# A change to a kernel

A Trainium2 kernel in raw Bass. Each change is traced through the code before it is run; then its result is given, and at the end why.

## The inputs

From the reference program:

~~~python
D_MODEL = 1024
BATCH = 1
SEQ = 128
DEPTH = 1
DEC_BATCH = 1
DEC_SEQ = 2048
PAST_LEN = 256
GRID_W = 64
MIX_WIDTH = D_MODEL
POOL_WINDOWS = (2, 4, 8, 16)
POOL_WIDTH = MIX_WIDTH // 4
POOL_GROUP = POOL_WIDTH // len(POOL_WINDOWS)
ATTN_WIDTH = MIX_WIDTH - POOL_WIDTH
N_HEADS = 6
HEAD_DIM = ATTN_WIDTH // (2 * N_HEADS)
V_DIM = 2 * HEAD_DIM
IN_WIDTH = POOL_WIDTH + 3 * ATTN_WIDTH
N_EXPERTS = 16
CAPACITY_FACTOR = 2
D_EXPERT = D_MODEL
ROPE_BASE = 10000.0
EPS = 1e-6
Q_BLOCK = 128
kernel_name = "hybrid_pool_diffattn_ec_moe_diffusion_step"
_drawn_inputs = setup_inputs
def setup_inputs(seed: int = 0) -> dict:
    key = jax.random.key(seed)
    ks = jax.random.split(key, 32)
    f32 = jnp.float32
    nrm = lambda k, shape, s: jax.random.normal(k, shape, f32) * s
    D = D_MODEL
    return {
        "x_prompt": nrm(ks[0], (BATCH, SEQ, D), 1.0),
        "x_sample": nrm(ks[1], (DEC_BATCH, DEC_SEQ, D), 1.0),
        "cache_k": nrm(ks[2], (DEC_BATCH, DEPTH, PAST_LEN, N_HEADS, 2, HEAD_DIM), 1.0),
        "cache_v": nrm(ks[3], (DEC_BATCH, DEPTH, PAST_LEN, N_HEADS, V_DIM), 1.0),
        "c": nrm(ks[4], (DEC_BATCH, D), 1.0),
        "c_ctx": nrm(ks[5], (D,), 1.0),
        "norm1_g": 1.0 + nrm(ks[6], (DEPTH, D), 0.02),
        "norm2_g": 1.0 + nrm(ks[7], (DEPTH, D), 0.02),
        "w_ada": nrm(ks[8], (DEPTH, D, 6 * D), 0.5 * D ** -0.5),
        "b_ada": nrm(ks[9], (DEPTH, 6 * D), 0.02),
        "w_in": nrm(ks[10], (DEPTH, D, IN_WIDTH), D ** -0.5),
        "q_norm_g": 1.0 + nrm(ks[11], (DEPTH, HEAD_DIM), 0.02),
        "k_norm_g": 1.0 + nrm(ks[12], (DEPTH, HEAD_DIM), 0.02),
        "lambda_q1": nrm(ks[13], (DEPTH, HEAD_DIM), 0.1),
        "lambda_k1": nrm(ks[14], (DEPTH, HEAD_DIM), 0.1),
        "lambda_q2": nrm(ks[15], (DEPTH, HEAD_DIM), 0.1),
        "lambda_k2": nrm(ks[16], (DEPTH, HEAD_DIM), 0.1),
        "subln_g": 1.0 + nrm(ks[17], (DEPTH, V_DIM), 0.02),
        "w_pool": nrm(ks[18], (DEPTH, len(POOL_WINDOWS), POOL_GROUP, POOL_GROUP), POOL_GROUP ** -0.5),
        "pool_scale": 1.0 + nrm(ks[19], (DEPTH, POOL_WIDTH), 0.1),
        "w_out": nrm(ks[20], (DEPTH, MIX_WIDTH, D), MIX_WIDTH ** -0.5),
        "w_router": nrm(ks[21], (DEPTH, D, N_EXPERTS), D ** -0.5),
        "w_gate": nrm(ks[22], (DEPTH, N_EXPERTS, D, D_EXPERT), D ** -0.5),
        "w_up": nrm(ks[23], (DEPTH, N_EXPERTS, D, D_EXPERT), D ** -0.5),
        "w_down": nrm(ks[24], (DEPTH, N_EXPERTS, D_EXPERT, D), D_EXPERT ** -0.5),
    }
def setup_inputs(seed=0):
    import zlib
    import numpy as np
    out = dict(_drawn_inputs(seed))
    spreads = {}
    factors = {'cache_k': 6.348,
     'cache_v': 5.296,
     'norm1_g': 2.875,
     'norm2_g': 8.0,
     'q_norm_g': 8.0,
     'k_norm_g': 3.16,
     'lambda_q1': 8.0,
     'lambda_k1': 8.0,
     'lambda_q2': 8.0,
     'lambda_k2': 8.0,
     'subln_g': 8.0,
     'pool_scale': 4.328}
    for name, (base, spread) in spreads.items():
        noise = np.random.default_rng([zlib.crc32(name.encode()), seed]).standard_normal(out[name].shape)
        drawn = base * np.exp(spread * noise) if base else spread * noise
        out[name] = __import__('jax').numpy.asarray(drawn.astype(out[name].dtype))
    for name, factor in factors.items():
        out[name] = (out[name] * factor).astype(out[name].dtype)
    return out
~~~

## The kernel

This version passes the check below. Parts that the changes do not touch are left out, as marked.

~~~python
from contextlib import ExitStack
import numpy as np
import concourse.bass as bass
from concourse import mybir
F32 = mybir.dt.float32
F32R = mybir.dt.float32r
BF16 = mybir.dt.bfloat16
U32 = mybir.dt.uint32
ALU = mybir.AluOpType
ACT = mybir.ActivationFunctionType
AX = mybir.AxisListType.X
P = 128
D = 1024
KD = D // P
T = 2048
TP = 128
NS = T // P
NT = NS + 1
PAST = 256
NPAST = PAST // P
H = 6
# ... lines 22 to 24 left out
KEYS = PAST + T
GRID_W = 64
EPS = 1e-6
LAMBDA_INIT = 0.2
NE = 16
CAP = 2 * T // NE
CAPP = 2 * TP // NE
SLOTS = CAPP + CAP
# ... lines 33 to 42 left out
def stage_condition(nc, g, io):
# ... lines 44 to 47 left out
    with ExitStack() as ctx:
        def sb(name, shape, dt=F32):
            return ctx.enter_context(nc.sbuf_tensor(name, shape, dt))
# ... lines 51 to 69 left out
        ps_t = ctx.enter_context(nc.psum_tensor("a_ps_t", [P, 4, 512], F32))
        ps_p = ctx.enter_context(nc.psum_tensor("a_ps_p", [P, 2, 512], F32))
        ps_m = ctx.enter_context(nc.psum_tensor("a_ps_m", [P, 512], F32))
        ps_ab = ctx.enter_context(nc.psum_tensor("a_ps_ab", [P, 512], F32))
# ... lines 74 to 141 left out
        def _(act):
# ... lines 143 to 154 left out
            nc.scalar.copy(wp[:, 0], wp_raw[:]).then_inc(wp_hi, 1)
            for q, (n0, nt) in enumerate(GROUPS):
# ... lines 157 to 165 left out
                for fc in range(2):
# ... lines 167 to 169 left out
                    nc.scalar.copy(dst, ps_p[:, fc, 0:nt * P]).then_inc(p_done, 1)
        @block.vector
        def _(dve):
            dve.wait_ge(c_in, 32)
            nc.vector.tensor_copy(cT[:], c_raw[:].rearrange("p b k -> p k b")).then_inc(c_packed, 1)
            def mod_rows(s):
# ... lines 176 to 178 left out
                nc.vector.tensor_tensor(mod[:, 512 * s:512 * s + 512], ps_m[0:2, :], mod[:, 512 * s:512 * s + 512],
                                        ALU.add).then_inc(mod_done, 1)
            def means(q):
                n0, nt = GROUPS[q]
                dve.wait_ge(ss_done, n0 + nt)
                nc.vector.tensor_scalar(ms[:, n0:n0 + nt], ss[:, n0:n0 + nt], 1.0 / D, EPS, ALU.mult,
                                        ALU.add).then_inc(ms_done, 1)
            def scale_x(q):
                n0, nt = GROUPS[q]
                dve.wait_ge(rinv_done, q + 1)
                for n in range(n0, n0 + nt):
                    nc.vector.tensor_scalar(xt[:, n % 8, :], xt[:, n % 8, :], rinv[:, n:n + 1], None,
                                            ALU.mult).then_inc(xn_done, 1)
# ... lines 192 to 199 left out
            nc.vector.scalar_tensor_tensor(g1row[:], mod[:, D:2 * D], 1.0, g1row[:], ALU.add,
                                           ALU.mult).then_inc(a1_done, 1)
# ... lines 202 to 206 left out
            for q, (n0, nt) in enumerate(GROUPS):
# ... lines 208 to 214 left out
                for k in range(KD):
# ... lines 216 to 218 left out
                    nc.vector.tensor_scalar(h32[:, k % 2, 0:w], ps_t[:, k % 4, 0:w], ab[:, 0, k, b:b + 1],
                                            ab[:, 1, k, b:b + 1], ALU.mult, ALU.add).then_inc(h32_done, 1)
# ... lines 221 to 230 left out
        def _(pe):
            def ada(s):
# ... lines 233 to 235 left out
                for k in range(KD):
                    mm = nc.tensor.matmul(ps_m[0:2, :], scT[:, k, :], slab[:, s % 2, k, :], start=(k == 0),
                                          stop=(k == KD - 1))
                mm.then_inc(slab_used, 1)
# ... lines 240 to 244 left out
            for v, rows in enumerate((g1row, mod)):
                for k in range(KD):
                    o = 2 * (KD * v + k)
                    mm = nc.tensor.matmul(ps_ab[:, o:o + 2], rows[:, k * P:k * P + P], g.ident[0:2, 0:2],
                                          start=True, stop=True)
            mm.then_inc(ab_ready, 1)
            for q, (n0, nt) in enumerate(GROUPS):
                w = nt * P
                pe.wait_ge(xn_done, n0 + nt)
                for k in range(KD):
                    if KD * q + k >= 4:
                        pe.wait_ge(h32_done, KD * q + k - 3)
                    for j in range(nt):
                        mm = nc.tensor.transpose(ps_t[:, k % 4, j * P:j * P + P],
                                                 xt[:, (n0 + j) % 8, k * P:k * P + P], g.ident[:])
                    mm.then_inc(xT_ready, 1)
# ... lines 261 to 265 left out
                for fc in range(2):
                    if q:
                        pe.wait_ge(p_done, 2 * (q - 1) + fc + 1)
                    for k in range(KD):
                        for a, b in ((0, 0), (0, 1), (1, 0)):
                            mm = nc.tensor.matmul(ps_p[:, fc, 0:w], wp[:, a, k, fc * P:fc * P + P],
                                                  hg[:, q % 2, 0:nt, b, k, :], start=(k == 0 and a + b == 0),
                                                  stop=(k == KD - 1 and a == 1))
                    mm.then_inc(p_ready, 1)
                if q < 4:
                    ada(FIRST + 2 * q + 1)
def stage_pool(nc, g, io):
# ... lines 278 to 280 left out
    with ExitStack() as ctx:
        def sb(name, shape, dt=F32):
            return ctx.enter_context(nc.sbuf_tensor(name, shape, dt))
# ... lines 284 to 293 left out
        cat = sb("cat_p", [P, 2, 4, 2, P], F32R)
# ... lines 295 to 301 left out
        cat_saved = [sem("p_cat_saved0"), sem("p_cat_saved1")]
# ... lines 303 to 309 left out
        def _(sp):
# ... lines 311 to 325 left out
            for n, (q, fc) in enumerate(JOBS):
                sp.wait_ge(cat_lo, n + 1)
                nt = 4 if q < 4 else 1
                sp.dma_start(g.cat[4 * q:4 * q + nt, :, fc].rearrange("t p l c -> p t l c"),
                             cat[:, n % 2, 0:nt].bitcast(F32)).then_inc(cat_saved[n % 2], 16)
# ... lines 331 to 336 left out
        def _(dve):
# ... lines 338 to 343 left out
            for src, out, n in ((g.pT, pooled, T), (g.pTp, pooled_p, TP)):
                e = n + 2 * PAD
                for fc in range(2):
# ... lines 347 to 352 left out
                    else:
                        linked(nc.vector.tensor_tensor(sums[:, 1, 2:e - 1], sums[:, 0, 1:e - 2], sums[:, 0, 3:e],
                                                       ALU.add))
                        linked(nc.vector.tensor_tensor(sums[:, 2, 4:e - 3], sums[:, 1, 2:e - 5], sums[:, 1, 6:e - 1],
                                                       ALU.add))
                        linked(nc.vector.tensor_tensor(sums[64:P, 0, 8:e - 8], sums[64:P, 2, 4:e - 12],
                                                       sums[64:P, 2, 12:e - 4], ALU.add))
                        ends = ((0, 2), (64, 0))
                    for r, s in ends:
                        for side, at in ((0, PAD), (1, e - 2 * PAD)):
                            linked(nc.vector.tensor_tensor(sums[r:r + 64, s, at:at + PAD],
                                                           sums[r:r + 64, s, at:at + PAD],
                                                           edge[r:r + 64, fc, side, :], ALU.mult))
                        ins = nc.vector.scalar_tensor_tensor(out[r:r + 64, fc, :], sums[r:r + 64, s, PAD:PAD + n],
                                                             inv_w[r:r + 64, fc:fc + 1], x[r:r + 64, PAD:PAD + n],
                                                             ALU.mult, ALU.subtract)
                        ins.then_inc(pooled_done, 1)
                    dve.wait_ge(pooled_done, 2 * (fc + 1) + (4 if n == TP else 0))
            for n, (q, fc) in enumerate(JOBS):
                nt = 4 if q < 4 else 1
                dve.wait_ge(cat_hi, n + 1)
                nc.vector.scalar_tensor_tensor(cat[:, n % 2, 0:nt, 1, :],
                                               ps[:, n % 4, 0:nt * P].rearrange("p (t c) -> p t c", c=P),
                                               pscale[:, fc:fc + 1], cat[:, n % 2, 0:nt, 0, :].bitcast(F32),
                                               ALU.mult, ALU.subtract).then_inc(cat_lo, 1)
            dve.wait_ge(trig_in, 16 * 7)
            for v in range(2):
                for j in range(4):
                    nc.vector.tensor_tensor(tabs[:, :, v, j, :], trig[:, v],
                                            gains[:, v, j // 2:j // 2 + 1, :].broadcast_to([P, NT, HD]),
                                            ALU.mult).then_inc(tabs_done, 1)
        @block.scalar
        def _(act):
            act.wait_ge(small_in, 48)
            for n, (q, fc) in enumerate(JOBS):
                nt = 4 if q < 4 else 1
                act.wait_ge(mm_done, n + 1)
                if n >= 2:
                    act.wait_ge(cat_saved[n % 2], 16 * (n // 2))
                nc.scalar.activation(cat[:, n % 2, 0:nt, 0, :], ps[:, n % 4, 0:nt * P].rearrange("p (t c) -> p t c", c=P),
                                     ACT.Copy, scale=pscale[:, fc:fc + 1]).then_inc(cat_hi, 1)
# ... lines 394 to 403 left out
class Slot:
    def __init__(self, h, i, j=None, odd=0, first=None):
# ... lines 406 to 408 left out
        self.par = ref % 2
        self.prev_par = 1 - self.par if ref else 0
        self.zero = j is None and i == 0
        self.front, self.back, self.qkv, self.kq = kinds(h, ref)
def kinds(h, i):
    front = None if h < 1 or h > H else ("prompt" if i == NS else "sample")
    if i:
        back = None if h < 1 or h > H else "sample"
    else:
        back = "prompt" if h >= 2 else None
    return front, back, h < H, (h < H if i else 1 <= h <= H)
def all_steps():
    return [(h, i) for h in range(H + 1) for i in range(NT)] + [(H + 1, 0)]
class Event:
    def __init__(self, sem, per, par=None, sync=None):
        self.sem, self.par, self.sync = sem, par, sync
# ... lines 425 to 439 left out
    def wait(self, eng, s, k=0):
        value = self.before(s) + k
        if isinstance(value, int):
            if value > 0:
                eng.wait_ge(self.sem, value)
        else:
            assert self.start[(s.h, s.first)] + (self.per[(s.h, s.first)] if s.odd else 0) + k > 0
            eng.wait_ge(self.sem, value)
            if self.sync and eng is self.sync[0]:
                eng.sem_inc(self.sync[1], 1)
def run_steps(eng, h, body):
    first = 3 if h <= 1 else 1
    for i in range(first):
        body(Slot(h, i))
    with eng.Fori(0, (NS - 1 - first) // 2) as j:
        for odd in range(2):
            body(Slot(h, None, j, odd, first))
    for i in range(NS - 1, NT):
        body(Slot(h, i))
def stage_heads(nc, g, io, outs):
    GROUPS = ((0, 1024), (1024, 2048), (2048, KEYS))
    BLOCKS = KEYS // P
# ... lines 462 to 467 stand in the diff
            return ctx.enter_context(nc.sbuf_tensor(name, shape, dt))
        def sem(name):
            sems.append(ctx.enter_context(nc.semaphore(name)))
            return sems[-1]
        sync_passed = sem("sync_passed")
        def event(name, per, par=None):
            return Event(sem(name), per, par, (nc.sync, sync_passed))
        kT = sb("kT", [P, 2, 2, KEYS], F32R)
        kTp = sb("kTp", [P, 2, 2, P], F32R)
        v = sb("v", [P, 2, BLOCKS, P])
        vp = sb("vp", [P, 2, P])
# ... lines 479 to 491 left out
        qT_out = sb("qT_out", [P, 2, 4 * P], F32R)
        qT = sb("qT", [P, 2, 4 * P], F32R)
        qTp = sb("qTp", [P, 2, 4 * P], F32R)
# ... lines 495 to 499 left out
        on = sb("on", [P, P])
        cat = sb("cat_h", [P, 2, 2, P], F32R)
# ... lines 502 to 512 left out
        oss = sb("oss", [P, 1])
        oms = sb("oms", [P, 1])
        orr = sb("orr", [P, 1])
# ... lines 516 to 521 left out
        sg = sb("sg", [P, 1])
        ps_s = ctx.enter_context(nc.psum_tensor("ps_s", [P, 5 * 512], F32))
        ps_t = ctx.enter_context(nc.psum_tensor("ps_t", [P, 2, 512], F32))
        ps_m = ctx.enter_context(nc.psum_tensor("ps_m", [P, 512], F32))
        qT_dram = nc.dram_tensor("qT_d", (2, NS, P, 4 * P), F32).ap()
        def on_front(n_s, n_p):
            return lambda h, i, front, back, qkv, kq: {"sample": n_s, "prompt": n_p, None: 0}[front]
        def on_back(n_s, n_p):
            return lambda h, i, front, back, qkv, kq: {"sample": n_s, "prompt": n_p, None: 0}[back]
        def on_qkv(n):
            return lambda h, i, front, back, qkv, kq: n if qkv else 0
        def on_kq(n):
            return lambda h, i, front, back, qkv, kq: n if kq else 0
# ... lines 535 to 540 left out
        aT_act, aT_dve = event("aT_act", on_back(ACT_COPIES, 1)), event("aT_dve", on_back(5 - ACT_COPIES, 0))
        o_done, o_sq_done, oms_done, orr_done, on_done, oT_ready, o_hi, o_lo = (
            event(n, on_back(1, 1)) for n in ("o_done", "o_sq_done", "oms_done", "orr_done", "on_done", "oT_ready", "o_hi", "o_lo"))
        cat_saved = [event(f"cat_saved{q}", on_back(16, 16), q) for q in range(2)]
        qkv_ready, qk_copied, v_copied = (event(n, on_qkv(1)) for n in ("qkv_ready", "qk_copied", "v_copied"))
        hT_in = [event(f"hT_in{q}", on_qkv(16), q) for q in range(2)]
# ... lines 547 to 549 left out
        sin_done, hi_done, kq_ready, kq_copied = (event(n, on_kq(2)) for n in ("sin_done", "qk_hi", "kq_ready", "kq_copied"))
        qT_saved = [event(f"qT_saved{q}", lambda h, i, f, b, qkv, kq: 16 if kq and i else 0, q) for q in range(2)]
        qT_in = [event(f"qT_in{q}", on_front(16, 0), q) for q in range(2)]
        w_in, w_hi, w_lo = sem("w_in_h"), sem("w_hi"), sem("w_lo")
        past_in, past_hi, past_lo, past_ready, past_copied, ctx_saved = (
            sem(n) for n in ("past_in", "past_hi", "past_lo", "past_ready", "past_copied", "ctx_saved"))
# ... lines 556 to 558 left out
        def groups_of(kind):
            return GROUPS if kind == "sample" else ((0, P),)
        @block.sync
        def _(sp):
            def loads(t, prior):
                if t.qkv:
                    if prior is not None:
                        qkv_ready.wait(sp, prior, 1 if t.zero else 0)
                    sp.dma_start(hT[:, t.par].bitcast(F32).rearrange("p l k c -> p (l k c)"),
                                 g.hT[bass.ds(t.i, 1)].rearrange("o p c -> (o p) c")).then_inc(hT_in[t.par].sem, 16)
                if t.front == "sample":
                    if prior is not None:
                        s_ready.wait(sp, prior, 0)
                    if t.j is None and t.i < 2:
                        saver = Slot(t.h - 1, t.i + 1)
                        qT_saved[saver.par].wait(sp, saver, 16)
                    else:
                        for q in range(2):
                            sp.wait_ge(qT_saved[q].sem, qT_saved[q].start[(t.h, 0)])
# ... lines 578 to 580 left out
                if t.qkv:
                    if prior is not None:
                        if t.zero:
                            return
                        cos_done.wait(sp, prior, 1 if prior.kq else 0)
                        sin_done.wait(sp, prior, 2 if prior.kq else 0)
                    load_tab(t)
            def load_tab(t):
                sp.dma_start(tab[:, t.par].rearrange("p v j c -> p (v j c)"),
                             g.tabs[:, bass.ds(t.i, 1)].rearrange("p o c -> p (o c)")).then_inc(tab_in[t.par].sem, 16)
            def load_weights(h):
                if h:
                    sp.wait_ge(w_hi, h)
                    sp.wait_ge(w_lo, h)
# ... lines 595 to 614 left out
            def body(s):
                if s.zero and s.h < H:
# ... lines 617 to 622 left out
                if s.zero and s.h + 1 < H:
                    load_weights(s.h + 1)
                if s.zero and s.kq:
# ... lines 626 to 628 left out
                    v_copied.wait(sp, s)
                    sp.dma_start(outs["ctx_v"][0, 0, :, s.h - 1], vp[:, (s.h - 1) % 2]).then_inc(ctx_saved, 16)
                    if s.h < H:
                        load_tab(s)
                if s.kq and not s.zero:
                    kq_copied.wait(sp, s, 1)
                    sp.dma_start(qT_dram[s.h % 2, bass.ds(s.i - 1, 1)].rearrange("o p c -> (o p) c"),
                                 qT_out[:, s.par].bitcast(F32)).then_inc(qT_saved[s.par].sem, 16)
                if s.back:
                    o_lo.wait(sp, s, 1)
                    tile, head = (NS, s.h - 2) if s.zero else (s.i - 1, s.h - 1)
                    sp.dma_start(g.cat[bass.ds(tile, 1), :, 2 + head].rearrange("o p l c -> (o p) l c"),
                                 cat[:, s.par].bitcast(F32)).then_inc(cat_saved[s.par].sem, 16)
            for h in range(H + 1):
                run_steps(sp, h, body)
            s = Slot(H + 1, 0)
            o_lo.wait(sp, s, 1)
            sp.dma_start(g.cat[NS, :, 2 + H - 1], cat[:, 0].bitcast(F32)).then_inc(cat_saved[0].sem, 16)
            for ev in cat_saved + qT_saved:
                sp.wait_ge(ev.sem, ev.total)
            sp.wait_ge(ctx_saved, 32 * H)
        @block.tensor
        def _(pe):
            def scores(s, c):
                head = s.h - 1
                if c == 0:
                    if s.front == "sample":
                        qT_in[s.par].wait(pe, s, 16)
                    else:
                        kq_copied.wait(pe, s)
                    if s.zero:
                        kq_copied.wait(pe, s)
                        pe.wait_ge(past_copied, s.h)
                for n, (lo, hi) in enumerate(groups_of(s.front)):
                    if c == 1 and s.front == "sample":
                        exp_done.wait(pe, s, n + 1)
                    elif s.front == "sample" and not s.zero:
# ... lines 666 to 668 left out
                    stationary = qT[:, s.par] if s.front == "sample" else qTp[:, head % 2]
                    at = lo if s.front == "sample" else 1024 * c
                    for half in range(2):
                        lhs = stationary[:, (2 * c + half) * P:(2 * c + half + 1) * P]
                        for x in range(lo, hi, 512):
                            y = min(x + 512, hi)
                            keys = kT[:, head % 2, c, x:y] if s.front == "sample" else kTp[:, head % 2, c, :]
                            mm = nc.tensor.matmul(ps_s[:, at + x - lo:at + y - lo], lhs, keys, start=(half == 0),
                                                  stop=(half == 1))
                    mm.then_inc(s_ready.sem, 1)
            def turn(s, n):
                blocks = TGROUPS[n] if s.back == "sample" else [0]
                src = e[:, s.prev_par, 0] if s.back == "sample" else ep[:, 0]
                mixed.wait(pe, s, n + 1)
                if n == 0:
# ... lines 684 to 692 stand in the diff
                mm.then_inc(aT_ready.sem, 1)
            def weighted(s, n):
                head = s.h - 1 if s.back == "sample" else s.h - 2
                blocks = TGROUPS[n] if s.back == "sample" else [0]
                if n < ACT_COPIES:
                    aT_act.wait(pe, s, n + 1)
                else:
                    aT_dve.wait(pe, s, n - ACT_COPIES + 1)
                if n == 0:
                    qk_copied.wait(pe, s)
                    v_copied.wait(pe, s)
                    o_done.wait(pe, s)
                for m, b in enumerate(blocks):
                    vals = v[:, head % 2, b, :] if s.back == "sample" else vp[:, head % 2, :]
                    last = BLOCKS - 1 if s.back == "sample" else 0
                    mm = nc.tensor.matmul(ps_m[:, 0:P], aT[:, n % 2, m * P:m * P + P], vals, start=(b == 0),
                                          stop=(b == last))
                mm.then_inc(pv_part.sem, 1)
            def attention_back(s):
                if s.back == "prompt":
                    turn(s, 0)
                    weighted(s, 0)
                    return
                turn(s, 0)
                turn(s, 1)
                for n in range(5):
# ... lines 719 to 742 stand in the diff
                        mm = nc.tensor.transpose(ps_t[:, 0, (NPAST * c + t) * P:(NPAST * c + t + 1) * P],
                                                 past_parts[:, t, c].rearrange("p l d -> p (l d)"), g.ident[:])
                mm.then_inc(past_ready, 1)
            def turn_kq(s):
# ... lines 747 to 753 stand in the diff
                        mm = nc.tensor.transpose(ps_t[:, 1, (2 * c + half) * P:(2 * c + half + 1) * P],
                                                 parts[:, c, half:half + 2, :].rearrange("p l d -> p (l d)"),
# ... lines 756 to 761 stand in the diff
                for c in range(2):
                    mm = nc.tensor.transpose(ps_t[:, 0, c * P:c * P + P],
                                             parts[:, 2 + c, 0:2, :].rearrange("p l d -> p (l d)"), g.ident[:])
# ... lines 765 to 777 stand in the diff
                if s.back:
                    attention_back(s)
# ... lines 780 to 792 stand in the diff
        @block.scalar
        def _(act):
            def copy_turned(s, n):
                aT_ready.wait(act, s, n + 1)
                pv_part.wait(act, s, max(n - 1, 0))
                w_ = 4 * P if s.back == "sample" else P
                nc.scalar.copy(aT[:, n % 2, 0:w_], ps_t[:, n % 2, 0:w_]).then_inc(aT_act.sem, 1)
            def exps(s, c):
                negm_done.wait(act, s, c + 1)
                aT_ready.wait(act, s, 0)
                coef_done.wait(act, s, 0)
                for n, (lo, hi) in enumerate(groups_of(s.front)):
                    if s.front == "sample":
# ... lines 806 to 808 left out
                    nc.scalar.activation(out, src, ACT.Exp, bias=negm[:, s.par, c:c + 1], scale=HD ** -0.5,
                                         accum_out=acc).then_inc(exp_done.sem, 1)
            def body(s):
                if s.back:
                    for n in range(ACT_COPIES if s.back == "sample" else 1):
                        copy_turned(s, n)
                if s.front:
                    exps(s, 0)
                if s.zero and s.h < H:
                    act.wait_ge(w_in, 48 * (s.h + 1))
                    qkv_ready.wait(act, s)
                    nc.scalar.copy(w[:, 0], w_raw[:].rearrange("p k c n -> p k (c n)")).then_inc(w_hi, 1)
# ... lines 821 to 823 left out
                    nc.scalar.copy(past_parts[:, :, :, 0, :].bitcast(F32R), past[:]).then_inc(past_hi, 1)
                if s.back:
                    o_done.wait(act, s, 1)
                    nc.scalar.activation(o_sq[:], o[:], ACT.Square, accum_out=oss[:]).then_inc(o_sq_done.sem, 1)
                if s.kq:
                    rot_done.wait(act, s, 1)
                    kq_ready.wait(act, s)
                    nc.scalar.copy(parts[:, :, 0, :].bitcast(F32R), rot[:]).then_inc(hi_done.sem, 1)
                    nc.scalar.copy(parts[:, 0:2, 2, :].bitcast(F32R), rot[:, 0:2, :]).then_inc(hi_done.sem, 1)
                if s.front:
                    exps(s, 1)
                if s.qkv:
                    qkv_ready.wait(act, s, 1)
                    if s.kq:
                        qkn_done.wait(act, s, 1)
                    nc.scalar.copy(qk[:].rearrange("p j d -> p (j d)"), ps_m[:, 0:2 * P]).then_inc(qk_copied.sem, 1)
                    if s.j is None and s.i == NS:
                        dst = vp[:, s.h % 2, :]
                        if s.h >= 2:
                            act.wait_ge(ctx_saved, 32 * (s.h - 1))
# ... lines 844 to 864 stand in the diff
            for h in range(H + 1):
                run_steps(act, h, body)
            body(Slot(H + 1, 0))
        @block.gpsimd
        def _(pool):
            def body(s):
                if s.kq:
                    ms_done.wait(pool, s, 1)
                    nc.gpsimd.tensor_tensor(r4[:], ms4[:], g.nhalf[:, 0:4], ALU.pow).then_inc(r4_done.sem, 1)
                    qkn_done.wait(pool, s, 1)
                    tab_in[s.prev_par].wait(pool, s, 0)
                    t = tab[:, s.prev_par]
                    nc.gpsimd.tensor_tensor(cosp[:], qkn[:], t[:, 0], ALU.mult).then_inc(cos_done.sem, 1)
                    def halves(x, b):
                        return x.rearrange("p j (a b c) -> p (j a) b c", a=2, b=2)[:, :, b, :]
                    for b in range(2):
                        nc.gpsimd.tensor_tensor(halves(sinp[:], b), halves(qkn[:], 1 - b), halves(t[:, 1], b),
                                                ALU.mult).then_inc(sin_done.sem, 1)
                    cos_done.wait(pool, s, 1)
                    sin_done.wait(pool, s, 2)
                    hi_done.wait(pool, s)
                    lo_done.wait(pool, s)
# ... lines 887 to 899 stand in the diff
        @block.vector
        def _(dve):
            def coefficient(s):
                exp_done.wait(dve, s)
                sums = l3[:, s.prev_par] if s.back == "sample" else l3p[:, :, 0:1]
                o_done.wait(dve, s)
                nc.vector.tensor_reduce(l[:], sums, AX, ALU.add).then_inc(l_sum.sem, 1)
                l_sum.wait(dve, s, 1)
                nc.vector.reciprocal(rl[:], l[:]).then_inc(l_rec.sem, 1)
                l_rec.wait(dve, s, 1)
                mixed.wait(dve, s)
                nc.vector.scalar_tensor_tensor(coef[:], l[:, 0:1], rl[:, 1:2], neglam[:], ALU.mult,
                                               ALU.mult).then_inc(coef_done.sem, 1)
                coef_done.wait(dve, s, 1)
            def mix(s, n):
                if s.back == "sample":
# ... lines 916 to 919 left out
                nc.vector.scalar_tensor_tensor(a, b, coef[:], a, ALU.mult, ALU.add).then_inc(mixed.sem, 1)
            def maximum(s, c, n):
                lo, hi = groups_of(s.front)[n]
                at = lo if s.front == "sample" else 1024 * c
                per = len(groups_of(s.front))
                s_ready.wait(dve, s, per * c + n + 1)
                nc.vector.tensor_reduce(mx[:, c, n:n + 1], ps_s[:, at:at + hi - lo], AX, ALU.max).then_inc(mx_part.sem, 1)
            def negate(s, c):
                per = len(groups_of(s.front))
# ... lines 929 to 932 left out
                nc.vector.tensor_scalar(negm[:, s.par, c:c + 1], mxc[:, c:c + 1], -HD ** -0.5, None,
                                        ALU.mult).then_inc(negm_done.sem, 1)
            def copy_turned(s, n):
# ... lines 936 to 938 left out
                nc.vector.tensor_copy(aT[:, n % 2, 0:w_], ps_t[:, n % 2, 0:w_]).then_inc(aT_dve.sem, 1)
            def body(s):
                if s.back:
                    coefficient(s)
                    mix(s, 0)
                    if s.back == "sample":
                        mix(s, 1)
                if s.front:
                    maximum(s, 0, 0)
                if s.back == "sample":
                    mix(s, 2)
                if s.front:
                    for n in range(1, len(groups_of(s.front))):
                        maximum(s, 0, n)
                    negate(s, 0)
                if s.back == "sample":
                    mix(s, 3)
                    mix(s, 4)
                if s.kq:
                    qk_copied.wait(dve, s)
                    sq_sum.wait(dve, s)
                    nc.vector.tensor_tensor(qk2[:], qk[:], qk[:], ALU.mult).then_inc(sq_done.sem, 1)
                    sq_done.wait(dve, s, 1)
                    nc.vector.tensor_reduce(sq4[:], qk2[:], AX, ALU.add).then_inc(sq_sum.sem, 1)
                    sq_sum.wait(dve, s, 1)
                    r4_done.wait(dve, s)
                    nc.vector.tensor_scalar(ms4[:], sq4[:], 1.0 / HD, EPS, ALU.mult, ALU.add).then_inc(ms_done.sem, 1)
                if s.back == "sample":
                    for n in range(ACT_COPIES, 5):
                        copy_turned(s, n)
                if s.zero and s.h < H:
                    dve.wait_ge(w_hi, s.h + 1)
                    nc.vector.tensor_tensor(w[:, 1], w_raw[:].rearrange("p k c n -> p k (c n)"),
                                            w[:, 0].bitcast(F32), ALU.subtract).then_inc(w_lo, 1)
                    dve.wait_ge(past_hi, s.h + 1)
                    nc.vector.tensor_tensor(past_parts[:, :, :, 1, :].bitcast(F32R), past[:],
                                            past_parts[:, :, :, 0, :], ALU.subtract).then_inc(past_lo, 1)
                if s.kq:
                    r4_done.wait(dve, s, 1)
                    cos_done.wait(dve, s)
                    sin_done.wait(dve, s)
                    nc.vector.tensor_tensor(qkn[:], qk[:], r4[:].rearrange("p (j o) -> p j o", o=1).broadcast_to([P, 4, HD]),
                                            ALU.mult).then_inc(qkn_done.sem, 1)
                if s.back:
                    pv_part.wait(dve, s, 5 if s.back == "sample" else 1)
                    on_done.wait(dve, s)
# ... lines 985 to 1006 stand in the diff
            pairs = lam_in[:].rearrange("p (a b) d -> p a b d", b=2)
            nc.vector.tensor_tensor(lam_prod[:], pairs[:, :, 0, :], pairs[:, :, 1, :], ALU.mult).then_inc(lam_step, 1)
            dve.wait_ge(lam_step, 1)
            nc.vector.tensor_reduce(lam2[:], lam_prod[:], AX, ALU.add).then_inc(lam_step, 1)
            dve.wait_ge(lam_step, 3)
            nc.vector.tensor_tensor(neglam[:], lam_e[:, 1:2], lam_e[:, 0:1], ALU.subtract).then_inc(lam_step, 1)
            dve.wait_ge(lam_step, 4)
            nc.vector.tensor_scalar(neglam[:], neglam[:], -LAMBDA_INIT, None, ALU.add).then_inc(lam_step, 1)
            nc.vector.tensor_scalar(sg[:], sg_raw[:], 1.0 - LAMBDA_INIT, None, ALU.mult).then_inc(lam_step, 1)
            dve.wait_ge(lam_step, 6)
            for h in range(H + 1):
                run_steps(dve, h, body)
            body(Slot(H + 1, 0))
# ... lines 1020 to 1022 left out
def stage_output(nc, g, io, outs):
    LOOP_FROM, LOOP_PAIRS = 3, 6
    sems = []
    with ExitStack() as ctx:
        def sb(name, shape, dt=F32):
            return ctx.enter_context(nc.sbuf_tensor(name, shape, dt))
# ... lines 1029 to 1035 left out
        cat = sb("cat_o", [P, 2, KD, 2, P], F32R)
# ... lines 1037 to 1050 left out
        ps_y = ctx.enter_context(nc.psum_tensor("ps_y", [P, 2, 2, 512], F32))
        ps_t = ctx.enter_context(nc.psum_tensor("o_ps_t", [P, 2, 512], F32))
        ps_l = ctx.enter_context(nc.psum_tensor("ps_l", [P, 512], F32))
# ... lines 1054 to 1076 left out
        def _(sp):
# ... lines 1078 to 1081 left out
            def tile_of(t):
                return bass.ds(t, 1)
            def load(t, par, prompt, before):
                hold(y_ready, t - 1)
                sp.dma_start(cat[:, par].bitcast(F32).rearrange("p k l c -> p (k l c)"),
                             g.cat[tile_of(t)].rearrange("o p k l c -> (o p) (k l c)")).then_inc(cat_in[par], 16)
# ... lines 1088 to 1122 left out
        def _(pe):
            def turn(t, par):
                wait_positive(pe, h2_done, t + 1)
                wait_positive(pe, h2T_done, 2 * t)
                for half in range(2):
                    for k in range(4 * half, 4 * half + 4):
                        mm = nc.tensor.transpose(ps_t[:, half, (k % 4) * P:(k % 4) * P + P], h2[:, par, k * P:k * P + P],
                                                 g.ident[:])
                    mm.then_inc(h2T_ready, 1)
            def logits(t, par):
# ... lines 1133 to 1135 left out
                for k in range(KD):
                    mm = nc.tensor.matmul(ps_l[:, 0:NE], h2T[:, k, :], w_router[:, k, :], start=(k == 0),
                                          stop=(k == KD - 1))
                mm.then_inc(logits_ready, 1)
            def body(t, par, prompt, before):
# ... lines 1141 to 1146 left out
                for k in range(KD):
                    for a, b in ((0, 0), (0, 1), (1, 0)):
                        for half in range(2):
                            mm = nc.tensor.matmul(ps_y[:, par, half, :], cat[:, par, k, a, :],
# ... lines 1151 to 1154 left out
                mm.then_inc(y_ready, 1)
# ... lines 1156 to 1162 left out
        def _(dve):
# ... lines 1164 to 1168 left out
            for b in range(2):
                nc.vector.scalar_tensor_tensor(rows[:, b, 2, :], rows[:, b, 2, :], 1.0, g2[:], ALU.add,
                                               ALU.mult).then_inc(rows_made, 1)
            dve.wait_ge(rows_made, 2)
            def softmax(t):
# ... lines 1174 to 1177 left out
                nc.vector.tensor_scalar(nmax[:], lmax[:], -1.0, None, ALU.mult).then_inc(nmax_done, 1)
# ... lines 1179 to 1182 left out
                nc.vector.tensor_scalar(dst, lexp[:], lrec[:], None, ALU.mult).then_inc(aff_done, 1)
            def body(t, par, prompt, before):
                wait_positive(dve, x1_saved[par], 16 * before)
                wait_positive(dve, y_ready, t + 1)
                for half in range(2):
                    sl = slice(512 * half, 512 * half + 512)
                    nc.vector.tensor_tensor(x1[:, par, sl], ps_y[:, par, half, :], rows[:, prompt, 0, sl],
                                            ALU.mult).then_inc(gated, 1)
                wait_positive(dve, x_in[par], 16 * before + 16)
                wait_positive(dve, gated, 2 * t + 2)
                nc.vector.tensor_tensor(x1[:, par, :], x1[:, par, :], xt[:, par, :], ALU.add).then_inc(x1_done, 1)
# ... lines 1194 to 1196 left out
                nc.vector.tensor_scalar(ms[:, par:par + 1], ss[:, par:par + 1], 1.0 / D, EPS, ALU.mult,
                                        ALU.add).then_inc(ms_done, 1)
# ... lines 1199 to 1201 left out
                nc.vector.scalar_tensor_tensor(h2[:, par, :], x1[:, par, :], rinv[:, par:par + 1],
                                               rows[:, prompt, 2, :], ALU.mult, ALU.mult).then_inc(scaled, 1)
                wait_positive(dve, scaled, t + 1)
                nc.vector.tensor_tensor(h2[:, par, :], h2[:, par, :], rows[:, prompt, 1, :], ALU.add).then_inc(h2_done, 1)
# ... lines 1206 to 1208 left out
        def _(act):
            for k in range(KD):
                act.wait_ge(wraw_in[k % 2], 16 * (k // 2 + 1))
                nc.scalar.copy(w[:, 0, k, :], w_raw[:, k % 2, :]).then_inc(whi, 1)
# ... lines 1213 to 1216 left out
            def copies(t):
                wait_positive(act, logits_ready, t)
                for half in range(2):
                    wait_positive(act, h2T_ready, 2 * t + half + 1)
                    nc.scalar.copy(h2T[:, 4 * half:4 * half + 4, :],
                                   ps_t[:, half, :].rearrange("p (k c) -> p k c", c=P)).then_inc(h2T_done, 1)
# ... lines 1223 to 1234 left out
        def _(pool):
            def body(t, par, prompt, before):
                wait_positive(pool, ms_done, t + 1)
                wait_positive(pool, scaled, t - 1)
                nc.gpsimd.tensor_tensor(rinv[:, par:par + 1], ms[:, par:par + 1], g.nhalf[:, 0:1],
                                        ALU.pow).then_inc(rinv_done, 1)
            run_tiles(pool, body)
def stage_select(nc, g):
    BITS = 30
    sems = []
    with ExitStack() as ctx:
        def sb(name, shape, dt=F32):
            return ctx.enter_context(nc.sbuf_tensor(name, shape, dt))
# ... lines 1248 to 1293 left out
        def _(dve):
# ... lines 1295 to 1298 left out
            with dve.Fori(0, BITS) as r:
# ... lines 1300 to 1305 left out
                nc.vector.tensor_scalar(drop[:].rearrange("p b e -> p (b e)"), ps_c[:, 0:2 * NE], float(CAP),
                                        bit_f[:], ALU.is_lt, ALU.mult).then_inc(dropped, 1)
# ... lines 1308 to 1312 left out
                nc.vector.tensor_scalar(bit_f[:], bit_f[:], 0.5, None, ALU.mult).then_inc(halved, 1)
# ... lines 1314 to 1375 left out
def stage_experts(nc, g, io, outs):
# ... lines 1377 to 1380 left out
    with ExitStack() as ctx:
        def sb(name, shape, dt=F32):
            return ctx.enter_context(nc.sbuf_tensor(name, shape, dt))
# ... lines 1384 to 1406 left out
        ps_d = ctx.enter_context(nc.psum_tensor("ps_d", [P, 3, 512], F32))
        ps_x = ctx.enter_context(nc.psum_tensor("ps_x", [P, 512], F32))
        raw_in = [sem(f"raw_in{q}") for q in range(RAW)]
        w_hi, w_lo, slab_done = sem("e_whi"), sem("e_wlo"), sem("slab_done")
# ... lines 1411 to 1479 left out
        def _(pe):
# ... lines 1481 to 1498 left out
            def body(e, more):
                for s in range(SLABS):
# ... lines 1501 to 1503 left out
                    if s < 8:
# ... lines 1505 to 1507 left out
                        for f in range(2):
                            for k in range(KD):
                                for a, b in ((0, 0), (0, 1), (1, 0)):
                                    mm = nc.tensor.matmul(bank[:, f, 0:SLOTS], w_view(s, a)[:, k, f * P:f * P + P],
# ... lines 1512 to 1516 left out
                    else:
                        half, rows = (s - 8) // 2, (s - 8) % 2
                        wait_positive(pe, hid_lo, 4 * e + 2 + 2 * rows)
                        for m, (c0, wd) in enumerate(TILES):
                            if rows == 0:
                                wait_positive(pe, y_done, 6 * e + 3 * half + m + 1 - 3)
                            for kk in range(4):
                                k = 4 * rows + kk
                                for a, b in ((0, 0), (0, 1), (1, 0)):
                                    mm = nc.tensor.matmul(ps_d[:, m, :], hid[:, a, k, c0:c0 + wd], w_view(s, b)[:, kk, :],
# ... lines 1527 to 1547 left out
        def _(act):
# ... lines 1549 to 1557 left out
            def turned(e, k):
# ... lines 1559 to 1581 left out
        def _(dve):
# ... lines 1583 to 1618 left out
            def turned(e, k):
# ... lines 1620 to 1664 left out
def build(nc, io, outs, stop=None):
# ... lines 1666 to 1668 left out
    g.cat = nc.dram_tensor("cat_d", (NT, P, KD, 2, P), F32).ap()
    g.tabs = nc.dram_tensor("tabs_d", (P, NT, 8 * HD), F32).ap()
    g.h2 = nc.dram_tensor("h2_d", (NT * P, D), F32).ap()
    with ExitStack() as ctx:
        def sb(name, shape, dt=F32):
            return ctx.enter_context(nc.sbuf_tensor(name, shape, dt))
        g.ident = sb("ident", [P, P])
        g.nhalf = sb("nhalf", [P, 4])
# ... lines 1677 to 1735 left out
~~~

## The check

Each version is built for the chip and then run in the instruction-level simulator with its race detector on. The run must end, and the outputs must be finite and agree with the reference within bounds. A version can fail by a data race, a semaphore race, a deadlock, NaN or inf, wrong values, a read of memory that it has not written, or a refusal by the build. The simulator fills memory that was never written with NaN and refuses most reads of bytes that still belong to an earlier tile.

## Change 1, to the kernel above

~~~diff
--- before.py
+++ after.py
@@ -462,6 +462,7 @@
     TGROUPS = [list(range(b, min(b + 4, BLOCKS))) for b in range(0, BLOCKS, 4)]
     ACT_COPIES = 3
     W3 = 3 * P
+    EARLY = KD - 1
     sems = []
     with ExitStack() as ctx:
         def sb(name, shape, dt=F32):
@@ -684,9 +685,8 @@
                     kq_copied.wait(pe, s)
                     aT_dve.wait(pe, s)
                     aT_act.wait(pe, s)
-                elif n == 1:
                     o_lo.wait(pe, s)
-                else:
+                elif n >= 2:
                     aT_act.wait(pe, s, n - 1)
                 for m, b in enumerate(blocks):
                     mm = nc.tensor.transpose(ps_t[:, n % 2, m * P:m * P + P], src[:, b * P:b * P + P], g.ident[:])
@@ -719,24 +719,27 @@
                     weighted(s, n)
                     if n + 2 < 5:
                         turn(s, n + 2)
-            def project(s):
-                hT_in[s.par].wait(pe, s, 16)
-                if s.zero:
-                    pe.wait_ge(w_hi, s.h + 1)
-                    pe.wait_ge(w_lo, s.h + 1)
-                qk_copied.wait(pe, s)
-                v_copied.wait(pe, s)
-                o_done.wait(pe, s, 1 if s.back else 0)
-                for k in range(KD):
+            def project(s, ks):
+                if ks[0] == 0:
+                    hT_in[s.par].wait(pe, s, 16)
+                    if s.zero:
+                        pe.wait_ge(w_hi, s.h + 1)
+                        pe.wait_ge(w_lo, s.h + 1)
+                    qk_copied.wait(pe, s)
+                    v_copied.wait(pe, s)
+                    o_done.wait(pe, s, 1 if s.back else 0)
+                for k in ks:
                     for a, b in ((0, 0), (0, 1), (1, 0)):
                         mm = nc.tensor.matmul(ps_m[:, 0:W3], hT[:, s.par, a, k, :], w[:, b, k, :],
                                               start=(k == 0 and a + b == 0), stop=(k == KD - 1 and a == 1))
-                mm.then_inc(qkv_ready.sem, 1)
+                if ks[-1] == KD - 1:
+                    mm.then_inc(qkv_ready.sem, 1)
             def turn_past(s):
                 pe.wait_ge(past_hi, s.h + 1)
                 pe.wait_ge(past_lo, s.h + 1)
                 kq_copied.wait(pe, s)
                 aT_dve.wait(pe, s)
+                o_lo.wait(pe, s)
                 aT_act.wait(pe, s, 1 if s.back else 0)
                 for t in range(NPAST):
                     for c in range(2):
@@ -747,7 +750,6 @@
                 hi_done.wait(pe, s, 2)
                 lo_done.wait(pe, s, 1)
                 kq_copied.wait(pe, s)
-                o_lo.wait(pe, s)
                 aT_dve.wait(pe, s, 1 if s.back == "sample" else 0)
                 for c in range(2):
                     for half in range(2):
@@ -756,6 +758,7 @@
                                                  g.ident[:])
                 mm.then_inc(kq_ready.sem, 1)
                 aT_dve.wait(pe, s, 2 if s.back == "sample" else 0)
+                o_lo.wait(pe, s)
                 aT_act.wait(pe, s, {"sample": ACT_COPIES, "prompt": 1, None: 0}[s.back])
                 if s.zero and s.h < H:
                     pe.wait_ge(past_copied, s.h + 1)
@@ -765,13 +768,13 @@
                 mm.then_inc(kq_ready.sem, 1)
             def turn_out(s):
                 on_done.wait(pe, s, 1)
-                if s.kq:
-                    kq_copied.wait(pe, s, 1)
-                else:
-                    aT_dve.wait(pe, s, 1 if s.back == "sample" else 0)
-                    o_lo.wait(pe, s)
-                    kq_copied.wait(pe, s)
-                nc.tensor.transpose(ps_t[:, 1, 0:P], on[:], g.ident[:]).then_inc(oT_ready.sem, 1)
+                kq_copied.wait(pe, s)
+                o_lo.wait(pe, s)
+                aT_dve.wait(pe, s, 2 if s.back == "sample" else 0)
+                aT_act.wait(pe, s, ACT_COPIES if s.back == "sample" else 1)
+                if s.zero and s.h < H:
+                    pe.wait_ge(past_copied, s.h + 1)
+                nc.tensor.transpose(ps_t[:, 0, 2 * P:3 * P], on[:], g.ident[:]).then_inc(oT_ready.sem, 1)
             def body(s):
                 if s.front:
                     scores(s, 0)
@@ -780,13 +783,15 @@
                 if s.front:
                     scores(s, 1)
                 if s.qkv:
-                    project(s)
+                    project(s, range(EARLY))
                 if s.zero and s.h < H:
                     turn_past(s)
                 if s.kq:
                     turn_kq(s)
                 if s.back:
                     turn_out(s)
+                if s.qkv:
+                    project(s, range(EARLY, KD))
             for h in range(H + 1):
                 run_steps(pe, h, body)
             body(Slot(H + 1, 0))
@@ -844,21 +849,6 @@
                     else:
                         dst = v[:, s.h % 2, bass.ds(NPAST + s.i, 1), :].rearrange("p o c -> p (o c)")
                     nc.scalar.copy(dst, ps_m[:, 2 * P:3 * P]).then_inc(v_copied.sem, 1)
-                if s.kq:
-                    kq_ready.wait(act, s, 1)
-                    if s.zero:
-                        qdst, kdst = qTp[:, (s.h - 1) % 2, :], kTp[:, (s.h - 1) % 2]
-                    else:
-                        qT_saved[s.par].wait(act, s)
-                        qdst = qT_out[:, s.par, :]
-                        kdst = kT[:, s.h % 2, :, bass.ds(PAST + P * (s.i - 1), P)]
-                    nc.scalar.copy(qdst, ps_t[:, 1, :]).then_inc(kq_copied.sem, 1)
-                    kq_ready.wait(act, s, 2)
-                    nc.scalar.copy(kdst, ps_t[:, 0, 0:2 * P].rearrange("p (c n) -> p c n", c=2)).then_inc(kq_copied.sem, 1)
-                if s.back:
-                    oT_ready.wait(act, s, 1)
-                    cat_saved[s.par].wait(act, s, 0)
-                    nc.scalar.activation(cat[:, s.par, 0, :], ps_t[:, 1, 0:P], ACT.Copy, scale=sg[:]).then_inc(o_hi.sem, 1)
             act.wait_ge(lam_step, 2)
             nc.scalar.activation(lam_e[:], lam2[:], ACT.Exp).then_inc(lam_step, 1)
             act.wait_ge(lam_step, 6)
@@ -887,13 +877,14 @@
                     if not s.zero and s.h:
                         pool.wait_ge(ctx_saved, 32 * s.h)
                     nc.gpsimd.tensor_tensor(rot[:], cosp[:], sinp[:], ALU.add).then_inc(rot_done.sem, 1)
+                if s.back:
+                    oms_done.wait(pool, s, 1)
+                    nc.gpsimd.tensor_tensor(orr[:], oms[:], g.nhalf[:, 0:1], ALU.pow).then_inc(orr_done.sem, 1)
+                if s.kq:
                     hi_done.wait(pool, s, 1)
                     rot_done.wait(pool, s, 1)
                     nc.gpsimd.tensor_tensor(parts[:, :, 1, :].bitcast(F32R), rot[:], parts[:, :, 0, :],
                                             ALU.subtract).then_inc(lo_done.sem, 1)
-                if s.back:
-                    oms_done.wait(pool, s, 1)
-                    nc.gpsimd.tensor_tensor(orr[:], oms[:], g.nhalf[:, 0:1], ALU.pow).then_inc(orr_done.sem, 1)
             for h in range(H + 1):
                 run_steps(pool, h, body)
             body(Slot(H + 1, 0))
@@ -985,22 +976,43 @@
                     o_sq_done.wait(dve, s)
                     nc.vector.tensor_scalar(o[:], ps_m[:, 0:P], rl[:, 0:1], None, ALU.mult).then_inc(o_done.sem, 1)
                 if s.front:
-                    for n in range(len(groups_of(s.front))):
+                    maximum(s, 1, 0)
+                if s.back:
+                    o_sq_done.wait(dve, s, 1)
+                    orr_done.wait(dve, s)
+                    nc.vector.tensor_scalar(oms[:], oss[:], 1.0 / P, EPS, ALU.mult, ALU.add).then_inc(oms_done.sem, 1)
+                if s.front:
+                    for n in range(1, len(groups_of(s.front))):
                         maximum(s, 1, n)
                     negate(s, 1)
+                if s.back:
+                    orr_done.wait(dve, s, 1)
+                    oT_ready.wait(dve, s)
+                    nc.vector.tensor_scalar(on[:], o[:], orr[:], None, ALU.mult).then_inc(on_done.sem, 1)
                 if s.zero and s.h < H:
                     dve.wait_ge(past_ready, s.h + 1)
                     nc.vector.tensor_copy(kT[:, s.h % 2, :, 0:PAST], ps_t[:, 0, :].rearrange("p (c n) -> p c n", c=2)
                                           ).then_inc(past_copied, 1)
+                if s.kq:
+                    kq_ready.wait(dve, s, 1)
+                    if s.zero:
+                        qdst, kdst = qTp[:, (s.h - 1) % 2, :], kTp[:, (s.h - 1) % 2]
+                    else:
+                        qT_saved[s.par].wait(dve, s)
+                        qdst = qT_out[:, s.par, :]
+                        kdst = kT[:, s.h % 2, :, bass.ds(PAST + P * (s.i - 1), P)]
+                    nc.vector.tensor_copy(qdst, ps_t[:, 1, :]).then_inc(kq_copied.sem, 1)
+                    kq_ready.wait(dve, s, 2)
+                    if s.back:
+                        oT_ready.wait(dve, s, 1)
+                    nc.vector.tensor_copy(kdst, ps_t[:, 0, 0:2 * P].rearrange("p (c n) -> p c n", c=2)).then_inc(kq_copied.sem, 1)
                 if s.back:
-                    o_sq_done.wait(dve, s, 1)
-                    orr_done.wait(dve, s)
-                    nc.vector.tensor_scalar(oms[:], oss[:], 1.0 / P, EPS, ALU.mult, ALU.add).then_inc(oms_done.sem, 1)
-                    orr_done.wait(dve, s, 1)
-                    oT_ready.wait(dve, s)
-                    nc.vector.tensor_scalar(on[:], o[:], orr[:], None, ALU.mult).then_inc(on_done.sem, 1)
+                    oT_ready.wait(dve, s, 1)
+                    cat_saved[s.par].wait(dve, s, 0)
+                    turned = ps_t[:, 0, 2 * P:3 * P]
+                    nc.vector.tensor_scalar(cat[:, s.par, 0, :], turned, sg[:], None, ALU.mult).then_inc(o_hi.sem, 1)
                     o_hi.wait(dve, s, 1)
-                    nc.vector.scalar_tensor_tensor(cat[:, s.par, 1, :], ps_t[:, 1, 0:P], sg[:],
+                    nc.vector.scalar_tensor_tensor(cat[:, s.par, 1, :], turned, sg[:],
                                                    cat[:, s.par, 0, :].bitcast(F32), ALU.mult,
                                                    ALU.subtract).then_inc(o_lo.sem, 1)
             dve.wait_ge(lam_loaded, 16 * 5)
~~~

### Trace

1. The diff, in order.
 - `EARLY = KD - 1` is 7.
 - `turn`: the `o_lo` wait moves from n=1 to n=0; `elif n >= 2` keeps the `aT_act` wait.
 - `project(s, ks)`: k=0..6 and k=7 become separate calls into `ps_m`. The input waits stay with the first, `qkv_ready` with the last.
 - `turn_past`: gains `o_lo.wait`, for `ps_t` bank 0.
 - `turn_kq`: `o_lo.wait` moves from before the bank 1 writes to before the bank 0 writes.
 - `turn_out`: destination goes from `ps_t[:, 1, 0:P]` to `ps_t[:, 0, 2P:3P]`, with new waits.
 - PE body: project k=7 goes last.
 - ACT: loses the q copy, the k copy and the `cat` high part.
 - Pool: `orr` goes before `lo`.
 - DVE: `oms` comes after the first maximum, `on` after `negate`. It gains the q and k copies and the `cat` high part.

2. Split accumulation. Does anything write or read `ps_m` between k=6 and k=7? PE does `turn_past`, `turn_kq` and `turn_out` there, all into `ps_t`. The DVE read `ps_m[:, 0:P]` for `o` is ordered by `o_done.wait(pe, s, 1 if s.back else 0)` in the first call. ACT reads only after `qkv_ready.wait(act, s, 1)`. `start` is true only at k=0, a+b=0, and `stop` at k=7, a=1. By the Trainium skill's PSUM page, `first_mm` clears bits only in its own bank, so transposes in `ps_t` leave the open group alone. The sum is whole. `range(7)[0]` is 0 and `range(7, 8)[-1]` is 7, so one call takes the waits and one signals.

3. `hT` and `w` reuse. SP waits `qkv_ready` before overwriting `hT`, and ACT waits the previous slot's before overwriting `w`. The increment sits on the last matmul. The Trainium skill's TensorE page says matmuls start and end in program order, so it covers k=0..6. Closed.

4. `ps_t` bank 0 in a sample slot with kq, such as (2,5). Turns n=0, 2, 4 write it.
 - n=0 waits the previous slots' `kq_copied`, `aT_dve`, `aT_act` and `o_lo`; n=2 waits `aT_act`+1; n=4 waits `aT_act`+3.
 - `turn_kq` part 2 writes columns 0:2P after `aT_dve`+2, the previous `o_lo` and `aT_act`+3.
 - `turn_out` then writes 2P:3P. Could the DVE be reading 0:2P at that moment, a bank conflict? The DVE does `kq_ready.wait(dve, s, 2)` and, `if s.back`, `oT_ready.wait(dve, s, 1)` before the k copy. Both PE writes precede the read. The `cat` reads follow, and the next slot's n=0 waits `o_lo`, whose increment is on the last read. No conflict.

5. Bank 1. n=1 now has no wait of its own; is its last reader covered? Last readers are the DVE copy n=3 of the previous slot and the q copy. n=0's `aT_dve.wait(pe, s)` and `kq_copied.wait(pe, s)` cover both. n=3 waits `aT_act`+2. `turn_kq` part 1 waits `aT_dve`+1 and the previous `kq_copied`. Dropping `o_lo` there is sound because the turned output no longer lives in bank 1.

6. Zero slots. At (2,0) back is "prompt": n=0 only, bank 0, ACT copies. `turn_past` waits `aT_act`+1 and the previous `o_lo`, and fills bank 0. The DVE reads it into `kT` and increments `past_copied`. Part 1 of `turn_kq` may write bank 1 meanwhile; part 2 waits `past_copied` 3. `turn_out` also waits it. At (0,0) there is neither kq nor back, so no `past_copied` wait is in that slot. At (0,1) part 2 needs `hi_done`, from `rot`, from `qkn` of (0,1), which the DVE issues after its past copy. The skill gives the DVE queue as strict FIFO and says a DVE op starts after the previous pipeline empties; this read-before-write order therefore holds through the chain. At (6,0) no past copy exists and the test `s.h < H` skips it. At (7,0) only the prompt back runs: `turn_out` waits `on_done`, the prior counts and `aT_act`+1, all of which are produced.

7. Can slot s deadlock? PE needs `on_done` before k=7.
 - DVE `on` needs `orr` from Pool, Pool needs `oms_done`, and `oms` needs `maximum(s, 1, 0)` and `o_sq_done`.
 - `maximum(s, 1, 0)` needs `scores(s, 1)`, which PE issued earlier and which needs only `exps(s, 0)`.
 - ACT issues Square before its waits for `rot_done` and for this slot's `qkv_ready`. It depends on `o_done`, which the DVE issues before `maximum(s, 1, 0)`.
 - The rest of `maximum(s, 1, n)` needs `exps(s, 0)` too.
 - Pool now waits `oms_done` before `lo`. DVE reaches `oms` without waiting for `kq_ready`, so no loop through `turn_kq`.
 - The DVE past copy waits `past_ready`, which PE gives before it waits for `past_copied`.
 - The k copy waits `oT_ready`; `turn_out` waits `kq_copied.wait(pe, s)` with k=0, only earlier slots, and `on` precedes these copies on the DVE. No cycle.

8. SP against the later `qkv_ready`. When t is zero, `loads` may wait `qkv_ready` of the current slot (h,16). Could the producer need something SP issues only after that? PE needs `on`; the chain in step 7 uses, at (h,16), `hT_in` of this slot and `tab_in` of the previous one, loaded ahead. DVE `qT_saved[s.par].wait(dve, s)` and `cat_saved[s.par].wait(dve, s, 0)` count only earlier slots' stores, and k=7 needs neither. The exact call lines 617 to 622 are left out; the printed waits form no loop.

9. Moved writers. `qT_out` is overwritten after the earlier same-parity store, by `qT_saved`; its next store waits `kq_copied`+1, still the q copy. Both halves of `cat` follow `cat_saved` on the DVE. The second op reads half 0 after `o_hi.wait(dve, s, 1)`, as needed since the skill warns that DRAIN does not protect a same-engine read after write. `sg` is written by the DVE and `dve.wait_ge(lam_step, 6)` precedes the loops. `kT`, `kTp` and `qTp` readers wait `kq_copied`, which has all its increments from one engine.

10. Small buffers. `on` is written after the prior `oT_ready`, with `orr_done`+1 for `orr` and `o_sq_done`+1 implying `o_done`. `oms` is overwritten after prior `orr_done`. Pool's `rot`, read by `lo`, is still behind `rot_done.wait(pool, s, 1)`; the next `rot` waits `lo_done`.

11. Legality. Copies from PSUM to SBUF on the DVE are allowed, and `scalar_tensor_tensor` has one PSUM tensor. All outputs are 4-byte SBUF tiles starting at partition 0. Shapes match: [P,512] for q, [P,2,128] for k, [P,128] for `cat`. The high part is still written to the F32R tile before subtraction, so high plus low reconstructs the value.

12. `Event.wait` asserts a positive count in loops. `o_lo.wait(pe, s)` in `turn_kq` at h=0 was executed before too, with the same arguments. `turn_out` in a loop first occurs at h=1 from i=3, after (1,1) and (1,2) each gave `o_lo` 1. `qT_saved` has both parities stored by i=3, and `cat_saved` likewise. Lines 425 to 439 are left out, but the `turn_out`, `qT_saved` and `cat_saved` values are positive.

13. No fault stands. The riskiest new access is the transpose into bank 0 beside the unread k columns; `oT_ready.wait(dve, s, 1)` before the k copy closes it against the read, and `o_lo.wait(pe, s)` in the next slot's first turn closes reuse. The forecast is a pass, with residual risk in unprinted lines.

Verdict before the run: it passes the check (chance of passing: 87 in 100).

### Result

The version passed the check.

## Why change 1 passed

A near version failed with a data race:

~~~text
PsumBankConflict: PSUM bank conflict (core 0): DVE READ(ps_t) and the earlier PE WRITE(ps_t) both use PSUM bank 5, partitions 0-31, and nothing orders them: the earlier instruction is PE instruction #1144 and engine DVE is only synchronized with PE instructions through #1143.
Prior Instruction I-2990 :  PE Matmult wait:S[aT_act]>=3 out=[dt.float32@ps_t_set+256:[[1024, 128], [1, 128]]] in=[dt.float32@ident_set:[[128, 128], [1, 128]], dt.float32@on_set:[[128, 128], [1, 128]]] start_tensor_calc=True stop_tensor_calc=True is_transpose=True tile_size=(128, 128) tile_position=(0, 0)  update:S[oT_ready]++1
[cut]
~~~

From that version to this one:

~~~diff
--- before.py
+++ after.py
@@ -1004,4 +1004,6 @@
                     nc.vector.tensor_copy(qdst, ps_t[:, 1, :]).then_inc(kq_copied.sem, 1)
                     kq_ready.wait(dve, s, 2)
+                    if s.back:
+                        oT_ready.wait(dve, s, 1)
                     nc.vector.tensor_copy(kdst, ps_t[:, 0, 0:2 * P].rearrange("p (c n) -> p c n", c=2)).then_inc(kq_copied.sem, 1)
                 if s.back:
~~~

The place most likely to break is the new destination of `turn_out`, `ps_t[:, 0, 2 * P:3 * P]`. The DVE's k copy reads `ps_t[:, 0, 0:2 * P]` in the same bank. The columns differ, but the bank does not.

The change moves the k copy to DVE. After the second `kq_ready`, `kq_ready.wait(dve, s, 2)` releases it, while PE may go on to the transpose of `on`. What keeps the passing version right is `oT_ready.wait(dve, s, 1)` under `if s.back:` before the copy: the transpose must finish first. It cannot form a cycle, since `on` is issued earlier on DVE and `turn_out` waits `kq_copied` only with k=0.

The near version lacks exactly those two lines. Its message names a `DVE READ(ps_t)` and the PE transpose writing `ps_t_set+256` from `on_set`, with update `oT_ready`, both in PSUM bank 5. The five banks of `ps_s` likely come first, so bank 5 is bank 0 of `ps_t`. DVE was synchronized only through PE #1143, and the transpose is #1144.

The deciding rule is in the message and in the Trainium skill's PSUM page: two engines on one bank and quadrant must be ordered, even at disjoint columns. The page reports a hardware error for such overlap.

The trace in hindsight. The forecast was right. Step 4 decided it: it asked whether PE could write 2P:3P while DVE reads 0:2P, and closed it with the `oT_ready` wait that the near version lacks. Step 7 rightly tested that same wait for a cycle.

Step 6 says of DVE that "a DVE op starts after the previous pipeline empties". The Trainium skill's VectorE page adds that a next op that is not held starts earlier, so this claim is too wide. The order there rests on the DVE queue being in order and on the later waits; the simulator pass settles the doubt for the checker only.

Steps 8 and 12 leaned on left-out lines; the pass settles those doubts for the checker. The recounted semaphore offsets agree with the code.

To carry over. When a transposed output moves into a PSUM bank that another engine still reads, check the order per bank rather than per column, and check that the wait which orders the write before the read closes no cycle.
